# Two-layer transformer with three attention branches and a gated convolutional feed-forward

A Trainium2 kernel in raw Bass, and a series of changes to it. Each change is traced through the code, then its result is given.

The kernel runs `DEPTH` = 2 layers on `x`, held as 16 chunks of 128 features by 256 tokens. The sync engine streams weights into the four slots of `w_raw`; the scalar engine rounds each slot into `w_hi`, the vector engine puts the remainder into `w_lo`, and the tensor engine forms each weight product from three matmuls into the `acc` banks. Attention goes pair by pair over 16 head pairs in three branches, with rotation, masking, exponentials, transposes, values and scaling shared among the engines. Gpsimd supplies the sums of squares of `x`, the reciprocal roots, the cosine products and most low parts of activations. Every order between engines comes from counting semaphores; some are seeded by the vector engine at the start, so that first uses pass.

## The inputs

The reference program's inputs, by name, type and shape:

~~~text
x: float32 [1, 256, 2048]
ln_attn: float32 [2, 2048]
w_in: float32 [2, 2048, 5120]
sink_b: float32 [2, 10]
rpb_c: float32 [2, 10, 15, 31]
mix_gain: float32 [2, 2048]
w_out: float32 [2, 2048, 2048]
ln_ffn: float32 [2, 2048]
w_up: float32 [2, 2048, 11264]
conv_w: float32 [2, 3, 11264]
conv_b: float32 [2, 11264]
w_down: float32 [2, 5632, 2048]
ln_final: float32 [2048]
~~~

## The kernel

This version passes the check below. Parts that the changes do not touch are left out, as marked.

~~~python
from contextlib import ExitStack
import numpy as np
import concourse.bass as bass
from concourse import mybir
P = 128
F32 = mybir.dt.float32
F32R = mybir.dt.float32r
ALU = mybir.AluOpType
ACT = mybir.ActivationFunctionType
DEPTH, D, T, HD, D_FF = 2, 2048, 256, 64, 5632
HA, HB, HC, HKV = 12, 10, 10, 2
WA, WB, WKV, WC = HA * HD, HB * HD, HKV * HD, HC * HD
VCOLS = WA + WKV + WC
EPS = 1e-6
NEG = -1e30
KC = D // P
TT = T // P
NVB = VCOLS // 512
FC = D_FF // P
QUARTERS = 4
FQ = FC // QUARTERS
PA, PB, PC = HA // 2, HB // 2, HC // 2
PAIRS = PA + PB + PC
ROT = 2 * PA + 1 + PB
BRANCHES = ((0, WA), (WA, WB), (WA + WB, WC))
RING = 4
PIECE = 8 * P
PIECE_DOWN = FQ * P
G_V, G_PROJ, G_OUT, G_FFN = 0, 2 * NVB, 2 * NVB + 14, 2 * NVB + 14 + KC // 2
G_UP, G_DOWN = FQ, KC // 4
G_QUARTER = G_UP + G_DOWN
GROUPS = G_FFN + QUARTERS * G_QUARTER
MAIN = G_FFN
R_V, R_PROJ, R_MIX, R_OUT = 0, NVB, NVB + 14, NVB + 14 + KC // 2
R_FFN = R_OUT + KC // 2
R_QUARTER = FQ + KC // 2
ROUNDS = R_FFN + QUARTERS * R_QUARTER
O_LN1, O_MIX, O_LN2, O_CONV, O_SINK = 0, KC, 2 * KC, 3 * KC, 3 * KC + 8 * FC
NPAR = O_SINK + HB
O_COS, O_SIN, O_ROT, O_ID, O_ONE = 0, T, 2 * T, 2 * T + P, 2 * T + 2 * P
O_MASK = 2 * T + 3 * P
NCONST = O_MASK + 3 * TT * T
SEED_SLOT = RING
SEED_ACC = 1
SEED_SCORES = 1
SEED_HEAD = 2
SEED_PAIR = 1
SEED_ROT = 2
SEED_ROT_READ = 1
SEED_PROD = 1
SEED_SQ = 1
def build(nc, xT, w_main, w_up, w_down, bias_c, params, consts, outT):
    with ExitStack() as ctx:
        def sb(name, shape, dt=F32):
            return ctx.enter_context(nc.sbuf_tensor(name, shape, dt))
        def bank(name):
            return ctx.enter_context(nc.psum_tensor(name, [P, 512], F32))
        def sem(name):
            return ctx.enter_context(nc.semaphore(name))
# ... lines 60 to 72 left out
        with nc.sbuf_tensor("bias", [P, HC, TT * T], F32) as bias:
# ... lines 74 to 77 left out
        raw = [sb("raw0", [P, T]), sb("raw1", [P, T])]
        q_sb, k_sb = sb("q_sb", [P, T]), sb("k_sb", [P, T])
        rot_sin, rot_cos = sb("rot_sin", [P, T]), sb("rot_cos", [P, T])
        with nc.sbuf_tensor("s_sb", [P, 2, TT * T], F32) as s_sb:
            pass
        gate, value = sb("gate", [P, T]), sb("value", [P, T])
        silu, prod = sb("silu", [P, T]), sb("prod", [P, T])
        pt_sb = sb("pt_sb", [P, 2, TT * T])
        junk = sb("junk", [P, WA])
        mx, nmx = sb("mx", [P, 4]), sb("nmx", [P, 4])
        den, esink, den_all, rden = (sb(n, [P, 4]) for n in ("den", "esink", "den_all", "rden"))
        branch_ssq, branch_ms, branch_r = (sb(n, [P, 3, TT]) for n in ("branch_ssq", "branch_ms", "branch_r"))
        sq, sq_sum = sb("sq", [P, T]), sb("sq_sum", [P, T])
        ms, r_tok = sb("ms", [P, TT]), sb("r_tok", [P, TT])
        minus_half, zeros = sb("minus_half", [P, TT]), sb("zeros", [P, T])
        diag = sb("diag", [P, TT, P])
        cos, sin = con[:, O_COS:O_COS + T], con[:, O_SIN:O_SIN + T]
        rot_m, ident, ones = (con[:, o:o + P] for o in (O_ROT, O_ID, O_ONE))
        mask_a, mask_b, mask_c = (con[:, O_MASK + b * TT * T:O_MASK + (b + 1) * TT * T] for b in range(3))
        landed = [sem(f"landed{s}") for s in range(RING)]
        x_landed, par_landed, con_landed, bias_landed, stored = (
            sem(n) for n in ("x_landed", "par_landed", "con_landed", "bias_landed", "stored"))
        slot_used, v_tile0, rot_ready, scores_ready, transposed, pv_done, ssq_ready, r_ready, mixt_ready = (
            sem(n) for n in ("slot_used", "v_tile0", "rot_ready", "scores_ready", "transposed", "pv_done",
                             "ssq_ready", "r_ready", "mixt_ready"))
        hi_done, exp_done, pt_ready, h_hi_done, branch_sq, mix_hi_done, affine_done, silu_done, act_hi_done = (
            sem(n) for n in ("hi_done", "exp_done", "pt_ready", "h_hi_done", "branch_sq", "mix_hi_done",
                             "affine_done", "silu_done", "act_hi_done"))
        split_done, rot_read, rot_done, masked, maxed, den_done, recip_done, mixed_done = (
            sem(n) for n in ("split_done", "rot_read", "rot_done", "masked", "maxed", "den_done", "recip_done",
                             "mixed_done"))
        ms_done, diag_done, h_done, branch_ms_done, branch_scaled, tap_done = (
            sem(n) for n in ("ms_done", "diag_done", "h_done", "branch_ms_done", "branch_scaled", "tap_done"))
        cos_done, bias_ready, sq_done, sum_done, r_tok_done, branch_r_done, h_lo_done, prod_done, act_lo_done = (
            sem(n) for n in ("cos_done", "bias_ready", "sq_done", "sum_done", "r_tok_done", "branch_r_done",
                             "h_lo_done", "prod_done", "act_lo_done"))
        half_set, zeros_set, mask_begun = sem("half_set"), sem("zeros_set"), sem("mask_begun")
        acc_free = [sem("acc_free0"), sem("acc_free1")]
        def par_col(l, col):
            return par[:, bass.ds(l * NPAR + col, 1)]
        block = ctx.enter_context(nc.Block())
        @block.sync
        def _(sp):
            sp.dma_start(x[:], xT).then_inc(x_landed, 16)
            def load(g, s, src, cols):
                sp.wait_ge(split_done, RING * g + s + 1)
                sp.dma_start(w_raw[:, s, 0:cols], src).then_inc(landed[s], 16)
            with sp.Fori(0, DEPTH) as l:
                with sp.Fori(0, MAIN) as i:
                    for s in range(RING):
                        load(l * GROUPS + i, s, w_main[bass.ds(l * MAIN + i, 1), s].rearrange("a p c -> (a p) c"), PIECE)
                with sp.Fori(0, QUARTERS) as q:
                    with sp.Fori(0, G_UP) as i:
                        for s in range(RING):
                            load(l * GROUPS + q * G_QUARTER + i + G_FFN, s,
                                 w_up[bass.ds(l * FC + q * FQ + i, 1), s].rearrange("a p c -> (a p) c"), PIECE)
                    with sp.Fori(0, G_DOWN) as i:
                        for s in range(RING):
                            load(l * GROUPS + q * G_QUARTER + i + (G_FFN + G_UP), s,
                                 w_down[bass.ds(l * (QUARTERS * G_DOWN) + q * G_DOWN + i, 1), s].rearrange("a p c -> (a p) c"),
                                 PIECE_DOWN)
            for c in range(0, KC, 4):
                sp.wait_ge(h_done, DEPTH * 2 * KC + c + 4)
                sp.dma_start(outT[:, c:c + 4], h_full[:, c:c + 4]).then_inc(stored, 16)
            sp.wait_ge(stored, 16 * KC // 4)
        @block.tensor
        def _(pe):
            def mm3(out, hi, lo, start, stop, stationary_hi, stationary_lo):
                pe.matmul(out, stationary_hi, hi, start=start, stop=False)
                pe.matmul(out, stationary_hi, lo, start=False, stop=False)
                return pe.matmul(out, stationary_lo, hi, start=False, stop=stop)
            def piece_split(g, s):
                pe.wait_ge(split_done, RING * g + s + (SEED_SLOT + 1))
            def acc_taken(l, rnd, b):
                pe.wait_ge(acc_free[b], l * ROUNDS + rnd + SEED_ACC)
            def chunk(l, g, s0, rnd, b, k_ready=None):
                acc_taken(l, rnd, b)
                for k in range(KC):
                    s, kk = s0 + k // 8, k % 8
                    if kk == 0:
                        piece_split(g, s)
                    if k_ready:
                        k_ready(k)
                    w = slice(kk * P, (kk + 1) * P)
                    last = mm3(acc[b][:, 0:T], h_hi[:, k], h_lo[:, k], k == 0, k == KC - 1, w_hi[s][:, w], w_lo[s][:, w])
                    if kk == 7:
                        last.then_inc(slot_used, 1)
            def norm(n):
                for t in range(TT):
                    last = pe.matmul(aux[:, T + t:T + t + 1], sq_sum[:, t * P:(t + 1) * P], ones[:, 0:1],
                                     start=True, stop=True)
                last.then_inc(ssq_ready, 1)
                for t in range(TT):
                    pe.wait_ge(diag_done, 2 * n + t + 1)
                    last = pe.matmul(aux[:, t * P:(t + 1) * P], ones, diag[:, t], start=True, stop=True)
                last.then_inc(r_ready, 1)
            def rotate(l, i, b):
                pe.wait_ge(acc_free[b], l * ROUNDS + i + (R_PROJ + SEED_ACC + 1))
                pe.wait_ge(rot_read, l * ROT + 2 * i + (b + SEED_ROT_READ))
                pe.matmul(aux[:, 0:T], rot_m, raw[b][:], start=True, stop=True).then_inc(rot_ready, 1)
            def scores(l, pair):
                for hh in range(2):
                    pe.wait_ge(masked, l * (2 * PAIRS) + 2 * pair + (hh - 1 + SEED_HEAD))
                    rows = slice(hh * HD, (hh + 1) * HD)
                    for t in range(TT):
                        last = pe.matmul(scores_ps[hh][:, t * T:(t + 1) * T], q_sb[rows, t * P:(t + 1) * P],
                                         k_sb[rows, :], start=True, stop=True)
                    last.then_inc(scores_ready, 1)
            def transposes(l, pair):
                for hh in range(2):
                    pe.wait_ge(exp_done, l * (2 * PAIRS) + 2 * pair + (hh + 1))
                    pe.wait_ge(pt_ready, l * (2 * PAIRS) + 2 * pair + (hh - 1 + SEED_HEAD))
                    for kb in range(TT):
                        for t in range(TT):
                            last = pe.transpose(pt_ps[hh][:, kb * T + t * P:kb * T + (t + 1) * P],
                                                s_sb[:, hh, t * T + kb * P:t * T + (kb + 1) * P], ident)
                    last.then_inc(transposed, 1)
            def values(l, pair, vcol):
                pe.wait_ge(mixed_done, l * PAIRS + pair + SEED_PAIR)
                for hh in range(2):
                    pe.wait_ge(pt_ready, l * (2 * PAIRS) + 2 * pair + (hh + 1 + SEED_HEAD))
                    for t in range(TT):
                        for kb in range(TT):
                            last = pe.matmul(o_ps[:, (hh * TT + t) * HD:(hh * TT + t + 1) * HD],
                                             pt_sb[:, hh, kb * T + t * P:kb * T + (t + 1) * P],
                                             v[:, kb, bass.ds(vcol + hh * HD, HD)], start=kb == 0, stop=kb == TT - 1)
                last.then_inc(pv_done, 1)
            def mix_t(l, c):
                acc_taken(l, R_MIX + c // 2, c % 2)
                for t in range(TT):
                    last = pe.transpose(acc[c % 2][:, t * P:(t + 1) * P], mixed[:, t, c * P:(c + 1) * P], ident)
                last.then_inc(mixt_ready, 1)
            pe.wait_ge(con_landed, 16)
            with pe.Fori(0, DEPTH) as l:
                lg = l * GROUPS
                pe.wait_ge(sum_done, l * (5 * (KC + 1)) + (KC + 1))
                norm(2 * l)
                with pe.Fori(0, NVB) as blk:
                    for half in range(2):
                        for s in range(RING):
                            piece_split(lg + 2 * blk + half, s)
                            for t in range(TT):
                                if half == 0 and s == 0:
                                    acc_taken(l, blk, t)
                                for kk in range(2):
                                    k = half * 8 + s * 2 + kk
                                    if t == 0:
                                        pe.wait_ge(h_lo_done, l * (2 * KC) + (k + 1))
                                    cols = slice(kk * 512, (kk + 1) * 512)
                                    tok = slice(t * P, (t + 1) * P)
                                    pe.matmul(acc[t][:], h_hi[:, k, tok], w_hi[s][:, cols], start=k == 0, stop=False)
                                    pe.matmul(acc[t][:], h_hi[:, k, tok], w_lo[s][:, cols], start=False, stop=False)
                                    last = pe.matmul(acc[t][:], h_lo[:, k, tok], w_hi[s][:, cols], start=False,
                                                     stop=k == KC - 1)
                                if k == KC - 1 and t == 0:
                                    last.then_inc(v_tile0, 1)
                            last.then_inc(slot_used, 1)
                def step_a(i, pairs_before):
                    chunk(l, lg + i + G_PROJ, 0, i + R_PROJ, 0)
                    if pairs_before >= 1:
                        rotate(l, i - 1, 1)
                    if pairs_before >= 2:
                        transposes(l, i - 2)
                    chunk(l, lg + i + G_PROJ, 2, i + R_PROJ, 1)
                    if pairs_before >= 2:
                        values(l, i - 2, (i - 2) * P)
                    if pairs_before >= 1:
                        pe.wait_ge(rot_done, l * ROT + 2 * i + SEED_ROT)
                        scores(l, i - 1)
                    rotate(l, i, 0)
# ... lines 248 to 269 left out
                def step_c(i):
                    pair, at = PA + PB + i, PA + 3 + i
                    chunk(l, lg + G_PROJ + at, 0, R_PROJ + at, 0)
                    transposes(l, pair - 2)
                    if i == 0:
                        pe.wait_ge(rot_done, l * ROT + ROT + SEED_ROT)
                    else:
                        pe.wait_ge(acc_free[0], l * ROUNDS + (R_PROJ + at + SEED_ACC))
                        pe.wait_ge(acc_free[1], l * ROUNDS + (R_PROJ + at + SEED_ACC))
                    scores(l, pair - 1)
                    chunk(l, lg + G_PROJ + at, 2, R_PROJ + at, 1)
                    values(l, pair - 2, WA if i < 2 else WA + WKV + (i - 2) * P)
# ... lines 282 to 301 left out
                def mix_ready(k):
                    pe.wait_ge(acc_free[k % 2], l * ROUNDS + (R_MIX + k // 2 + SEED_ACC + 1))
                chunk(l, lg + G_OUT, 0, R_OUT, 0, mix_ready)
                chunk(l, lg + G_OUT, 2, R_OUT, 1)
                with pe.Fori(1, KC // 2) as i:
                    chunk(l, lg + i + G_OUT, 0, i + R_OUT, 0)
                    chunk(l, lg + i + G_OUT, 2, i + R_OUT, 1)
                pe.wait_ge(sum_done, l * (5 * (KC + 1)) + 2 * (KC + 1))
                norm(2 * l + 1)
                def h_ready(k):
                    pe.wait_ge(h_lo_done, l * (2 * KC) + (KC + k + 1))
                with pe.Fori(0, QUARTERS) as q:
# ... lines 314 to 319 left out
                    def down(i, first):
                        for s in range(RING):
                            acc_taken(l, r0 + 2 * i + (R_FFN + FQ + s // 2), s % 2)
                            piece_split(g0 + i + (G_FFN + G_UP), s)
                            for k in range(FQ):
                                if first and s == 0:
                                    pe.wait_ge(act_lo_done, l * FC + q * FQ + (k + 1 + SEED_PROD))
                                w = slice(k * P, (k + 1) * P)
                                last = mm3(acc[s % 2][:, 0:T], act_hi[:, k], act_lo[:, k], k == 0, k == FQ - 1,
                                           w_hi[s][:, w], w_lo[s][:, w])
                            last.then_inc(slot_used, 1)
                    down(0, True)
                    with pe.Fori(1, G_DOWN) as i:
                        down(i, False)
            pe.wait_ge(sum_done, DEPTH * 5 * (KC + 1) + (KC + 1))
            norm(2 * DEPTH)
        @block.scalar
        def _(act):
            def hi(g, s, cols=PIECE):
                act.wait_ge(landed[s], 16 * g + 16)
                act.wait_ge(slot_used, RING * g + s + 1)
                act.activation(w_hi[s][:, 0:cols], w_raw[:, s, 0:cols], ACT.Copy).then_inc(hi_done, 1)
            def chunk_ready(g, s):
                act.wait_ge(slot_used, RING * g + s + (SEED_SLOT + 1))
            def norm(n):
                for c in range(KC):
                    act.wait_ge(h_done, n * KC + (c + 1))
                    act.activation(h_hi[:, c], h_full[:, c], ACT.Copy).then_inc(h_hi_done, 1)
            def copy_raw(l, i, b, is_q):
                chunk_ready(l * GROUPS + i + G_PROJ, 1 + 2 * b)
                act.wait_ge(rot_done, l * ROT + 2 * i + (b - 1 + SEED_ROT))
                act.activation(raw[b][:], acc[b][:, 0:T], ACT.Copy,
                               scale=HD ** -0.5 if is_q else 1.0).then_inc(acc_free[b], 1)
            def copy_c(l, i, b):
                chunk_ready(l * GROUPS + (G_PROJ + PA + 3 + i), 1 + 2 * b)
                act.wait_ge(scores_ready, l * (2 * PAIRS) + 2 * (PA + PB + i) + SEED_SCORES)
                act.activation((k_sb if b else q_sb)[:], acc[b][:, 0:T], ACT.Copy,
                               scale=1.0 if b else HD ** -0.5).then_inc(acc_free[b], 1)
            def copy_pt(l, pair):
                for hh in range(2):
                    act.wait_ge(transposed, l * (2 * PAIRS) + 2 * pair + (hh + 1 + SEED_HEAD))
                    act.wait_ge(pv_done, l * PAIRS + pair + SEED_PAIR)
                    act.activation(pt_sb[:, hh], pt_ps[hh][:], ACT.Copy).then_inc(pt_ready, 1)
            def exps(l, pair, sink=None):
                act.wait_ge(recip_done, l * PAIRS + pair + SEED_PAIR)
                for hh in range(2):
# ... lines 366 to 375 left out
            def branch_squares(l, br):
                o, w = BRANCHES[br]
                last_pair = (PA, PA + PB, PAIRS)[br]
                act.wait_ge(mixed_done, l * PAIRS + (last_pair + SEED_PAIR))
                for t in range(TT):
                    act.wait_ge(branch_sq, 3 * TT * l + (TT * br + t + SEED_SQ))
                    act.activation(junk[:, 0:w], mixed[:, t, o:o + w], ACT.Square,
                                   accum_out=branch_ssq[:, br, t:t + 1]).then_inc(branch_sq, 1)
            def mix_hi(l, c):
                act.wait_ge(mixt_ready, l * KC + (c + 1))
                act.activation(h_hi[:, c], acc[c % 2][:, 0:T], ACT.Copy,
                               scale=par_col(l, O_MIX + c)).then_inc(mix_hi_done, 1)
            act.wait_ge(par_landed, 16)
            for s in range(RING):
                hi(0, s)
            with act.Fori(0, DEPTH) as l:
                lg = l * GROUPS
                norm(2 * l)
                with act.Fori(0, NVB) as blk:
                    for s in range(RING):
                        hi(lg + 2 * blk + 1, s)
                    for s in range(RING - 1):
# ... lines 398 to 401 left out
                    act.activation(v[:, 1, bass.ds(blk * 512, 512)], acc[1][:], ACT.Copy).then_inc(acc_free[1], 1)
                def step_a(i, pairs_before):
                    g = lg + i + (G_PROJ + 1)
                    hi(g, 0)
                    hi(g, 1)
                    copy_raw(l, i, 0, True)
                    if pairs_before >= 2:
                        copy_pt(l, i - 2)
                    hi(g, 2)
                    hi(g, 3)
                    copy_raw(l, i, 1, False)
                    if pairs_before >= 1:
                        exps(l, i - 1)
# ... lines 415 to 454 left out
                copy_pt(l, PAIRS - 1)
                for c in range(PA, PA + PB):
                    mix_hi(l, c)
                branch_squares(l, 2)
                for c in range(PA + PB, KC):
                    mix_hi(l, c)
                with act.Fori(0, KC // 2) as i:
                    for s in range(RING):
                        hi(lg + i + (G_OUT + 1), s)
                norm(2 * l + 1)
                with act.Fori(0, QUARTERS) as q:
                    g0 = lg + q * G_QUARTER
                    def up(j, cols):
# ... lines 468 to 473 left out
                        act.activation(gate[:], acc[0][:, 0:T], ACT.Identity,
                                       scale=par[:, bass.ds(col + (O_CONV + 1), 1)],
                                       bias=par[:, bass.ds(col + (O_CONV + 3), 1)]).then_inc(affine_done, 1)
                        hi(g, 2, cols)
                        act.wait_ge(acc_free[0], l * ROUNDS + q * R_QUARTER + j + (R_FFN + SEED_ACC + 1))
# ... lines 479 to 482 left out
                        act.activation(value[:], acc[1][:, 0:T], ACT.Identity,
                                       scale=par[:, bass.ds(col + (O_CONV + 5), 1)],
                                       bias=par[:, bass.ds(col + (O_CONV + 7), 1)]).then_inc(affine_done, 1)
                        act.wait_ge(prod_done, l * FC + f + (SEED_PROD + 1))
                        act.activation(act_hi[:, bass.ds(j, 1)].rearrange("p a t -> p (a t)"), prod[:],
# ... lines 488 to 498 left out
        def _(dve):
            def lo(g, s, cols=PIECE):
                dve.wait_ge(hi_done, RING * g + s + 1)
                dve.tensor_tensor(w_lo[s][:, 0:cols], w_raw[:, s, 0:cols], w_hi[s][:, 0:cols].bitcast(F32),
                                  ALU.subtract).then_inc(split_done, 1)
            def norm(n, gains):
                dve.wait_ge(ssq_ready, n + 1)
                dve.tensor_scalar(ms[:], aux[:, T:T + TT], 1.0 / D, EPS, ALU.mult, ALU.add).then_inc(ms_done, 1)
                dve.wait_ge(r_tok_done, n + 1)
                for t in range(TT):
                    dve.tensor_scalar(diag[:, t], ident, r_tok[:, t:t + 1], None, ALU.mult).then_inc(diag_done, 1)
                dve.wait_ge(r_ready, n + 1)
                for c in range(KC):
                    dve.scalar_tensor_tensor(h_full[:, c], x[:, c], gains(c), aux[:, 0:T], ALU.mult,
                                             ALU.mult).then_inc(h_done, 1)
            def rotated(l, i, b, pair, is_q):
                dve.wait_ge(rot_ready, l * ROT + 2 * i + (b + 1))
                dve.wait_ge(rot_done, l * ROT + 2 * i + (b + SEED_ROT))
                dve.tensor_tensor(rot_sin[:], aux[:, 0:T], sin, ALU.mult).then_inc(rot_read, 1)
                dve.wait_ge(rot_read, l * ROT + 2 * i + (b + SEED_ROT_READ + 1))
                dve.wait_ge(cos_done, l * ROT + 2 * i + (b + 1))
                dve.wait_ge(scores_ready, l * (2 * PAIRS) + 2 * pair + SEED_SCORES)
                dve.tensor_tensor((q_sb if is_q else k_sb)[:], rot_sin[:], rot_cos[:], ALU.add).then_inc(rot_done, 1)
            def mask(l, pair, masks, sink=None):
                for hh in range(2):
                    dve.wait_ge(scores_ready, l * (2 * PAIRS) + 2 * pair + (hh + 1 + SEED_SCORES))
                    dve.wait_ge(transposed, l * (2 * PAIRS) + 2 * pair + (hh - 1 + SEED_HEAD))
                    dve.sem_inc(mask_begun, 1)
                    for t in range(TT):
                        at = slice(t * T, (t + 1) * T)
                        last = dve.tensor_tensor_reduce(s_sb[:, hh, at], scores_ps[hh][:, at], masks[hh][:, at], 1.0,
                                                        -3e38, ALU.add, ALU.max, mx[:, 2 * hh + t:2 * hh + t + 1])
                    last.then_inc(masked, 1)
                    dve.wait_ge(masked, l * (2 * PAIRS) + 2 * pair + (hh + 1 + SEED_HEAD))
                    if sink is None:
                        last = dve.tensor_scalar(nmx[:, 2 * hh:2 * hh + 2], mx[:, 2 * hh:2 * hh + 2], -1.0, None, ALU.mult)
                    else:
                        last = dve.tensor_scalar(nmx[:, 2 * hh:2 * hh + 2], mx[:, 2 * hh:2 * hh + 2],
                                                 par_col(l, O_SINK + 2 * sink + hh), -1.0, ALU.max, ALU.mult)
                    last.then_inc(maxed, 1)
            def recip(l, pair, sink=None):
                dve.wait_ge(exp_done, l * (2 * PAIRS) + 2 * pair + 2)
                total = den
                if sink is not None:
                    dve.tensor_tensor(den_all[:], den[:], esink[:], ALU.add).then_inc(den_done, 1)
                    dve.wait_ge(den_done, PB * l + (sink + 1))
                    total = den_all
                dve.wait_ge(mixed_done, l * PAIRS + pair + SEED_PAIR)
                dve.reciprocal(rden[:], total[:]).then_inc(recip_done, 1)
            def outputs(l, pair):
                dve.wait_ge(recip_done, l * PAIRS + pair + (1 + SEED_PAIR))
                dve.wait_ge(pv_done, l * PAIRS + pair + (1 + SEED_PAIR))
                to = mixed[:, :, bass.ds(pair * P, P)].rearrange("p t (h d) -> p h t d", h=2)
                dve.tensor_tensor(to, o_ps[:, 0:2 * TT * HD].rearrange("p (h t d) -> p h t d", h=2, t=TT),
                                  rden[:].rearrange("p (h t) -> p h t", h=2).unsqueeze(3).to_broadcast([P, 2, TT, HD]),
                                  ALU.mult).then_inc(mixed_done, 1)
            def branch_norm(l, br):
                o, w = BRANCHES[br]
                dve.wait_ge(branch_sq, 3 * TT * l + (TT * br + TT + SEED_SQ))
                dve.tensor_scalar(branch_ms[:, br], branch_ssq[:, br], 1.0 / w, EPS, ALU.mult,
                                  ALU.add).then_inc(branch_ms_done, 1)
                dve.wait_ge(branch_r_done, 3 * l + (br + 1))
                for t in range(TT):
                    last = dve.tensor_scalar(mixed[:, t, o:o + w], mixed[:, t, o:o + w], branch_r[:, br, t:t + 1], None,
                                             ALU.mult)
                last.then_inc(branch_scaled, 1)
            def mix_lo(l, c):
                dve.wait_ge(mix_hi_done, l * KC + (c + 1))
                dve.scalar_tensor_tensor(h_lo[:, c], acc[c % 2][:, 0:T], par_col(l, O_MIX + c),
                                         h_hi[:, c].bitcast(F32), ALU.mult, ALU.subtract).then_inc(acc_free[c % 2], 1)
            def add_to_x(g, s, m, b, squared):
                dve.wait_ge(slot_used, RING * g + s + (SEED_SLOT + 1))
                dve.wait_ge(sq_done, squared)
                xm = x[:, bass.ds(m, 1)].rearrange("p a t -> p (a t)")
                dve.tensor_tensor(xm, acc[b][:, 0:T], xm, ALU.add).then_inc(acc_free[b], 1)
            for s_, n in ((slot_used, SEED_SLOT), (split_done, SEED_SLOT), (acc_free[0], SEED_ACC),
                          (acc_free[1], SEED_ACC), (scores_ready, SEED_SCORES), (transposed, SEED_HEAD),
                          (masked, SEED_HEAD), (pt_ready, SEED_HEAD), (pv_done, SEED_PAIR), (recip_done, SEED_PAIR),
                          (mixed_done, SEED_PAIR), (rot_done, SEED_ROT), (rot_read, SEED_ROT_READ),
                          (prod_done, SEED_PROD), (act_lo_done, SEED_PROD), (branch_sq, SEED_SQ)):
                dve.sem_inc(s_, n)
            dve.wait_ge(con_landed, 16)
            dve.wait_ge(par_landed, 16)
            dve.wait_ge(x_landed, 16)
            for s in range(RING):
                lo(0, s)
            with dve.Fori(0, DEPTH) as l:
                lg = l * GROUPS
                norm(2 * l, lambda c: par_col(l, O_LN1 + c))
                with dve.Fori(0, 2 * NVB) as i:
                    for s in range(RING):
                        lo(lg + i + 1, s)
                masks_a, masks_b = (mask_a, mask_a), (mask_b, mask_b)
                def step_a(i, pairs_before):
                    g = lg + i + (G_PROJ + 1)
                    lo(g, 0)
                    if pairs_before >= 2:
                        recip(l, i - 2)
                    if pairs_before >= 1:
                        rotated(l, i - 1, 1, i - 1, False)
                    lo(g, 1)
                    lo(g, 2)
                    lo(g, 3)
                    if pairs_before >= 2:
                        outputs(l, i - 2)
                    if pairs_before >= 1:
                        mask(l, i - 1, masks_a)
                    rotated(l, i, 0, i, True)
                step_a(0, 0)
                step_a(1, 1)
                with dve.Fori(2, PA) as i:
                    step_a(i, 2)
                g = lg + (G_PROJ + PA + 1)
                lo(g, 0)
                recip(l, PA - 2)
                rotated(l, PA - 1, 1, PA - 1, False)
                lo(g, 1)
                lo(g, 2)
                lo(g, 3)
                outputs(l, PA - 2)
                mask(l, PA - 1, masks_a)
                rotated(l, PA, 0, PA, False)
                rotated(l, PA, 1, PA, True)
                for j in range(1, PB):
                    r = 2 * PA + 1 + j
                    g = lg + (G_PROJ + r // 2 + 1)
                    lo(g, 2 * (r % 2))
                    lo(g, 2 * (r % 2) + 1)
                    recip(l, PA + j - 2, sink=j - 2 if j >= 2 else None)
                    mask(l, PA + j - 1, masks_b, sink=j - 1)
                    rotated(l, r // 2, r % 2, PA + j, True)
                    outputs(l, PA + j - 2)
                for i in range(PC):
                    g = lg + (G_PROJ + PA + 3 + i + 1)
                    pair = PA + PB + i
                    if i == 1:
                        dve.wait_ge(bias_ready, HC * (l + 1))
                    recip(l, pair - 2, sink=PB - 2 + i if i < 2 else None)
                    lo(g, 0)
                    lo(g, 1)
                    if i == 0:
                        mask(l, pair - 1, masks_b, sink=PB - 1)
                    else:
                        mask(l, pair - 1, (bias[:, 2 * i - 2], bias[:, 2 * i - 1]))
                    lo(g, 2)
                    lo(g, 3)
                    outputs(l, pair - 2)
                    if i == 2:
                        branch_norm(l, 0)
                    if i == 4:
                        branch_norm(l, 1)
                recip(l, PAIRS - 2)
                mask(l, PAIRS - 1, (bias[:, HC - 2], bias[:, HC - 1]))
                outputs(l, PAIRS - 2)
                for c in range(PA):
                    mix_lo(l, c)
                recip(l, PAIRS - 1)
                for c in range(PA, PA + 3):
                    mix_lo(l, c)
                outputs(l, PAIRS - 1)
                for c in range(PA + 3, PA + PB):
                    mix_lo(l, c)
                branch_norm(l, 2)
                for c in range(PA + PB, KC):
                    mix_lo(l, c)
                with dve.Fori(0, KC // 2) as i:
                    g = lg + i + G_OUT
# ... lines 666 to 670 left out
                with dve.Fori(0, QUARTERS) as q:
                    g0 = lg + q * G_QUARTER
                    def up(j, cols):
# ... lines 674 to 676 left out
                        for b, u in ((0, gate), (1, value)):
# ... lines 678 to 680 left out
                            dve.scalar_tensor_tensor(u[:, 1:T], acc[b][:, 0:T - 1],
                                                     par[:, bass.ds(col + (O_CONV + 4 * b), 1)], u[:, 1:T],
                                                     ALU.mult, ALU.add).then_inc(tap_done, 1)
                            dve.wait_ge(tap_done, l * (2 * FC) + 2 * f + (b + 1))
                            dve.scalar_tensor_tensor(u[:, 0:T - 1], acc[b][:, 1:T],
                                                     par[:, bass.ds(col + (O_CONV + 4 * b + 2), 1)], u[:, 0:T - 1],
                                                     ALU.mult, ALU.add).then_inc(acc_free[b], 1)
                    with dve.Fori(0, FQ - 1) as j:
                        up(j, PIECE)
                    up(FQ - 1, PIECE_DOWN)
                    def down(i, s):
                        add_to_x(g0 + i + (G_FFN + G_UP), s, 4 * i + s, s % 2,
                                 l * (5 * KC) + q * KC + 4 * i + (KC + s + 1))
# ... lines 694 to 699 left out
                    with dve.If(g0 + (G_FFN + G_QUARTER) < DEPTH * GROUPS):
                        for s in range(RING):
                            lo(g0 + (G_FFN + G_QUARTER), s)
            norm(2 * DEPTH, lambda c: par[:, DEPTH * NPAR + c:DEPTH * NPAR + c + 1])
        @block.gpsimd
        def _(pool):
            pool.dma_start(con[:], consts).then_inc(con_landed, 16)
            pool.dma_start(par[:], params).then_inc(par_landed, 16)
            pool.memset(minus_half[:], -0.5).then_inc(half_set, 1)
            pool.memset(zeros[:], 0.0).then_inc(zeros_set, 1)
            pool.wait_ge(zeros_set, 1)
            def squares_begin():
                pool.tensor_tensor(sq_sum[:], zeros[:], zeros[:], ALU.add).then_inc(sum_done, 1)
            def square(n, c):
                xc = x[:, bass.ds(c, 1)].rearrange("p a t -> p (a t)")
                pool.wait_ge(sum_done, n * (KC + 1) + c + 1)
                pool.tensor_tensor(sq[:], xc, xc, ALU.mult).then_inc(sq_done, 1)
                pool.wait_ge(sq_done, n * KC + c + 1)
                pool.tensor_tensor(sq_sum[:], sq_sum[:], sq[:], ALU.add).then_inc(sum_done, 1)
            def norm(n):
                pool.wait_ge(ms_done, n + 1)
                pool.tensor_tensor(r_tok[:], ms[:], minus_half[:], ALU.pow).then_inc(r_tok_done, 1)
            def h_los(n):
                for c in range(KC):
                    pool.wait_ge(h_hi_done, n * KC + (c + 1))
                    pool.tensor_tensor(h_lo[:, c], h_full[:, c], h_hi[:, c].bitcast(F32),
                                       ALU.subtract).then_inc(h_lo_done, 1)
            def cos_product(l, i, b):
                pool.wait_ge(acc_free[b], l * ROUNDS + i + (R_PROJ + SEED_ACC + 1))
                pool.wait_ge(rot_done, l * ROT + 2 * i + (b + SEED_ROT))
                pool.tensor_tensor(rot_cos[:], raw[b][:], cos, ALU.mult).then_inc(cos_done, 1)
            def branch_rsqrt(l, br):
                pool.wait_ge(branch_ms_done, 3 * l + (br + 1))
                pool.tensor_tensor(branch_r[:, br], branch_ms[:, br], minus_half[:], ALU.pow).then_inc(branch_r_done, 1)
            pool.wait_ge(half_set, 1)
            pool.wait_ge(con_landed, 16)
            pool.wait_ge(x_landed, 16)
            squares_begin()
            for c in range(KC):
                square(0, c)
            with pool.Fori(0, DEPTH) as l:
                pool.dma_start(bias[:], bias_c[bass.ds(l, 1)].rearrange("a p h c -> (a p) h c")).then_inc(bias_landed, 16)
                norm(2 * l)
                h_los(2 * l)
                pool.wait_ge(bias_landed, 16 * l + 16)
                for hc in range(HC):
                    pool.tensor_tensor(bias[:, hc], bias[:, hc], mask_c, ALU.add).then_inc(bias_ready, 1)
                with pool.Fori(0, ROT // 2) as i:
                    cos_product(l, i, 0)
                    cos_product(l, i, 1)
                for br in range(3):
                    branch_rsqrt(l, br)
                pool.wait_ge(ssq_ready, 2 * l + 1)
                squares_begin()
                with pool.Fori(0, KC // 2) as i:
                    for b in range(2):
                        pool.wait_ge(acc_free[b], l * ROUNDS + i + (R_OUT + SEED_ACC + 1))
                        square(5 * l + 1, 2 * i + b)
                norm(2 * l + 1)
                h_los(2 * l + 1)
                with pool.Fori(0, QUARTERS) as q:
                    def ffn(j):
                        f = q * FQ + j
                        pool.wait_ge(silu_done, l * FC + f + 1)
                        pool.wait_ge(acc_free[1], l * ROUNDS + q * R_QUARTER + j + (R_FFN + SEED_ACC + 1))
                        pool.wait_ge(act_lo_done, l * FC + f + SEED_PROD)
                        pool.tensor_tensor(prod[:], silu[:], value[:], ALU.mult).then_inc(prod_done, 1)
                        pool.wait_ge(act_hi_done, l * FC + f + 1)
                        at = bass.ds(j, 1)
                        pool.tensor_tensor(act_lo[:, at].rearrange("p a t -> p (a t)"), prod[:],
                                           act_hi[:, at].rearrange("p a t -> p (a t)").bitcast(F32),
                                           ALU.subtract).then_inc(act_lo_done, 1)
                    with pool.Fori(0, FQ) as j:
                        ffn(j)
                    pool.wait_ge(sum_done, (5 * l + q + 2) * (KC + 1))
                    pool.wait_ge(ssq_ready, 2 * l + 2)
                    squares_begin()
# ... lines 777 to 781 left out
def _constants():
    f32 = np.float32
    inv = (f32(10000.0) ** (-np.arange(0, HD, 2, dtype=f32) / f32(HD))).astype(f32)
    ang = np.arange(T, dtype=f32)[:, None] * inv[None, :]
    four = np.tile(ang.T, (4, 1))
    swap = np.zeros((P, P), f32)
    half = HD // 2
    for base in (0, HD):
        for d in range(half):
            swap[base + half + d, base + d] = -1.0
            swap[base + d, base + half + d] = 1.0
    q, k = np.arange(T)[:, None], np.arange(T)[None, :]
    times = np.zeros((T, T))
    for window, r in ((128, 1), (512, 4), (2048, 16)):
        times += (q % r == k % r) & (np.abs(q // r - k // r) <= window // (2 * r))
    with np.errstate(divide="ignore"):
        m_a = np.where(times > 0, np.log(times), NEG)
    m_b = np.where(np.abs(q - k) <= 128, 0.0, NEG)
    start = np.clip(q % 64 - 8, 0, 64 - 16)
    m_c = np.where((k % 64 >= start) & (k % 64 < start + 16), 0.0, NEG)
    tiled = [m.reshape(TT, P, T).transpose(1, 0, 2).reshape(P, TT * T).astype(f32) for m in (m_a, m_b, m_c)]
    return np.ascontiguousarray(np.concatenate(
        [np.cos(four), np.sin(four), swap, np.eye(P, dtype=f32), np.ones((P, P), f32), *tiled], 1).astype(f32))
def _chunks(w):
    n = w.shape[1] // P
    return w.reshape(2, 8, P, n, P).transpose(3, 0, 2, 1, 4).reshape(n, 2, P, PIECE)
def kernel(**inputs):
# ... lines 809 to 822 left out
        def by_turns(wq, wk):
            return np.stack([_chunks(wq), _chunks(wk)], 1).reshape(-1, P, PIECE)
# ... lines 825 to 855 left out
    args = [nc.dram_tensor(n, v_.shape, F32, kind="ExternalInput").ap() for n, v_ in arrays.items()]
    args.append(nc.dram_tensor("out_y", (P, KC, T), F32, kind="ExternalOutput").ap())
# ... lines 858 to 862 left out
~~~

## The check

Each version is built for the chip and then run in the instruction-level simulator with its race detector on. The run must end, and the outputs must be finite and agree with the reference within bounds. A version can fail by a data race (a PSUM bank conflict among them), a semaphore race, a deadlock, NaN or inf, wrong values, a read of memory that it has not written, or a refusal by the build. The simulator fills memory that was never written with NaN and refuses most reads of bytes that still belong to an earlier tile.

## Change 1, to the kernel above

~~~diff
--- before.py
+++ after.py
@@ -592,8 +592,6 @@
                 def step_a(i, pairs_before):
                     g = lg + i + (G_PROJ + 1)
                     lo(g, 0)
-                    if pairs_before >= 2:
-                        recip(l, i - 2)
                     if pairs_before >= 1:
                         rotated(l, i - 1, 1, i - 1, False)
                     lo(g, 1)
@@ -610,7 +608,6 @@
                     step_a(i, 2)
                 g = lg + (G_PROJ + PA + 1)
                 lo(g, 0)
-                recip(l, PA - 2)
                 rotated(l, PA - 1, 1, PA - 1, False)
                 lo(g, 1)
                 lo(g, 2)
~~~

The change removes the call of `recip` from the vector engine's `step_a` and the call for pair `PA - 2` that follows the `step_a` loop. Two things are to be checked: whether `rden` holds the reciprocals of the right pair whenever `outputs` reads it, and whether `recip_done` reaches every count that `outputs` and `exps` wait for.

`outputs` multiplies `o_ps` by `rden`, which `recip` fills and counts in `recip_done`. `step_a(i, 2)` runs for `i` from 2 to 5 and still calls `outputs(l, i - 2)` for pairs 0 to 3; `outputs(l, PA - 2)` follows for pair 4. The first `recip` left in the vector program is `recip(l, PA + j - 2, ...)` at `j` = 1, for pair 5, behind all five. `rden` would be read before its first write, but the wait in front of that read is met first.

`recip_done` starts at `SEED_PAIR` = 1. In layer 0, `outputs(l, 0)` waits for 0 + 0 + (1 + 1) = 2, and the calls that would add to it stand behind this wait in the same program. The vector engine parks on itself in `step_a(2, 2)`.

The scalar engine passes `exps(l, 0)` at 1 and parks at `exps(l, 1)`, which needs 2. The vector engine has done ten groups of `lo`, so `split_done` is 4 + 40 = 44; the sync engine's next load needs 45. The engines deadlock.

Verdict: it deadlocks.

Result: the version deadlocked.

~~~text
DeadlockException: Deadlock detected!
simulate(): machine quiescent with 10 timeline(s) still parked — deadlock:
  Core 0: DVE waits for an instruction of its own.
  The program has branches, so an instruction said to be still to come may never run.
  Core 0: DVE is stuck at I-5301 (EventSemaphore, just before kernel.py:552): recip_done (Sem133) is 1 and must be >= 2. DVE I-5442 (Reciprocal, kernel.py:547) would add 1, but comes 71 instructions after this wait, on the same engine; 10 more instructions would add to it.
  Core 0: ACT is stuck at I-7239 (FusedRegOps, just before kernel.py:372): recip_done (Sem133) is 1 and must be >= 2. DVE I-5442 (Reciprocal, kernel.py:547) would add 1, but comes 71 instructions after I-5301, where DVE is stuck; 10 more instructions would add to it.
[cut]
~~~

## Change 2, to the kernel above

~~~diff
--- before.py
+++ after.py
@@ -7,6 +7,7 @@
 F32R = mybir.dt.float32r
 ALU = mybir.AluOpType
 ACT = mybir.ActivationFunctionType
+AX = mybir.AxisListType
 DEPTH, D, T, HD, D_FF = 2, 2048, 256, 64, 5632
 HA, HB, HC, HKV = 12, 10, 10, 2
 WA, WB, WKV, WC = HA * HD, HB * HD, HKV * HD, HC * HD
@@ -89,14 +90,16 @@
         branch_ssq, branch_ms, branch_r = (sb(n, [P, 3, TT]) for n in ("branch_ssq", "branch_ms", "branch_r"))
         sq, sq_sum = sb("sq", [P, T]), sb("sq_sum", [P, T])
         ms, r_tok = sb("ms", [P, TT]), sb("r_tok", [P, TT])
+        silu_first = sb("silu_first", [P, TT])
         minus_half, zeros = sb("minus_half", [P, TT]), sb("zeros", [P, T])
         diag = sb("diag", [P, TT, P])
         cos, sin = con[:, O_COS:O_COS + T], con[:, O_SIN:O_SIN + T]
         rot_m, ident, ones = (con[:, o:o + P] for o in (O_ROT, O_ID, O_ONE))
         mask_a, mask_b, mask_c = (con[:, O_MASK + b * TT * T:O_MASK + (b + 1) * TT * T] for b in range(3))
         landed = [sem(f"landed{s}") for s in range(RING)]
-        x_landed, par_landed, con_landed, bias_landed, stored = (
-            sem(n) for n in ("x_landed", "par_landed", "con_landed", "bias_landed", "stored"))
+        x_landed, par_landed, id_landed, con_landed, mask_landed, bias_landed, stored = (
+            sem(n) for n in ("x_landed", "par_landed", "id_landed", "con_landed", "mask_landed", "bias_landed",
+                             "stored"))
         slot_used, v_tile0, rot_ready, scores_ready, transposed, pv_done, ssq_ready, r_ready, mixt_ready = (
             sem(n) for n in ("slot_used", "v_tile0", "rot_ready", "scores_ready", "transposed", "pv_done",
                              "ssq_ready", "r_ready", "mixt_ready"))
@@ -119,6 +122,8 @@
         @block.sync
         def _(sp):
             sp.dma_start(x[:], xT).then_inc(x_landed, 16)
+            sp.dma_start(par[:], params).then_inc(par_landed, 16)
+            sp.dma_start(con[:, O_ID:O_MASK], consts[:, O_ID:O_MASK]).then_inc(id_landed, 16)
             def load(g, s, src, cols):
                 sp.wait_ge(split_done, RING * g + s + 1)
                 sp.dma_start(w_raw[:, s, 0:cols], src).then_inc(landed[s], 16)
@@ -207,7 +212,7 @@
                 for t in range(TT):
                     last = pe.transpose(acc[c % 2][:, t * P:(t + 1) * P], mixed[:, t, c * P:(c + 1) * P], ident)
                 last.then_inc(mixt_ready, 1)
-            pe.wait_ge(con_landed, 16)
+            pe.wait_ge(id_landed, 16)
             with pe.Fori(0, DEPTH) as l:
                 lg = l * GROUPS
                 pe.wait_ge(sum_done, l * (5 * (KC + 1)) + (KC + 1))
@@ -232,6 +237,7 @@
                                 if k == KC - 1 and t == 0:
                                     last.then_inc(v_tile0, 1)
                             last.then_inc(slot_used, 1)
+                pe.wait_ge(con_landed, 16)
                 def step_a(i, pairs_before):
                     chunk(l, lg + i + G_PROJ, 0, i + R_PROJ, 0)
                     if pairs_before >= 1:
@@ -385,9 +391,14 @@
                 act.wait_ge(mixt_ready, l * KC + (c + 1))
                 act.activation(h_hi[:, c], acc[c % 2][:, 0:T], ACT.Copy,
                                scale=par_col(l, O_MIX + c)).then_inc(mix_hi_done, 1)
-            act.wait_ge(par_landed, 16)
+            act.wait_ge(half_set, 1)
+            act.wait_ge(x_landed, 16)
+            for t in range(4):
+                tok = slice(t * T // 4, (t + 1) * T // 4)
+                act.activation(h_full[:, :, tok], x[:, :, tok], ACT.Square).then_inc(sq_done, KC // 4)
             for s in range(RING):
                 hi(0, s)
+            act.wait_ge(par_landed, 16)
             with act.Fori(0, DEPTH) as l:
                 lg = l * GROUPS
                 norm(2 * l)
@@ -458,6 +469,7 @@
                 branch_squares(l, 2)
                 for c in range(PA + PB, KC):
                     mix_hi(l, c)
+                act.activation(silu_first[:], minus_half[:], ACT.Silu)
                 with act.Fori(0, KC // 2) as i:
                     for s in range(RING):
                         hi(lg + i + (G_OUT + 1), s)
@@ -577,9 +589,13 @@
                           (mixed_done, SEED_PAIR), (rot_done, SEED_ROT), (rot_read, SEED_ROT_READ),
                           (prod_done, SEED_PROD), (act_lo_done, SEED_PROD), (branch_sq, SEED_SQ)):
                 dve.sem_inc(s_, n)
-            dve.wait_ge(con_landed, 16)
+            dve.wait_ge(id_landed, 16)
             dve.wait_ge(par_landed, 16)
-            dve.wait_ge(x_landed, 16)
+            for t in range(4):
+                dve.wait_ge(sq_done, (t + 1) * KC // 4)
+                tok = slice(t * T // 4, (t + 1) * T // 4)
+                dve.tensor_reduce(sq_sum[:, tok], h_full[:, :, tok].rearrange("p k t -> p t k"), AX.X,
+                                  ALU.add).then_inc(sum_done, KC // 4 + t // 3)
             for s in range(RING):
                 lo(0, s)
             with dve.Fori(0, DEPTH) as l:
@@ -588,6 +604,8 @@
                 with dve.Fori(0, 2 * NVB) as i:
                     for s in range(RING):
                         lo(lg + i + 1, s)
+                dve.wait_ge(con_landed, 16)
+                dve.wait_ge(mask_landed, 16)
                 masks_a, masks_b = (mask_a, mask_a), (mask_b, mask_b)
                 def step_a(i, pairs_before):
                     g = lg + i + (G_PROJ + 1)
@@ -703,8 +721,6 @@
             norm(2 * DEPTH, lambda c: par[:, DEPTH * NPAR + c:DEPTH * NPAR + c + 1])
         @block.gpsimd
         def _(pool):
-            pool.dma_start(con[:], consts).then_inc(con_landed, 16)
-            pool.dma_start(par[:], params).then_inc(par_landed, 16)
             pool.memset(minus_half[:], -0.5).then_inc(half_set, 1)
             pool.memset(zeros[:], 0.0).then_inc(zeros_set, 1)
             pool.wait_ge(zeros_set, 1)
@@ -732,11 +748,9 @@
                 pool.wait_ge(branch_ms_done, 3 * l + (br + 1))
                 pool.tensor_tensor(branch_r[:, br], branch_ms[:, br], minus_half[:], ALU.pow).then_inc(branch_r_done, 1)
             pool.wait_ge(half_set, 1)
-            pool.wait_ge(con_landed, 16)
             pool.wait_ge(x_landed, 16)
-            squares_begin()
-            for c in range(KC):
-                square(0, c)
+            pool.dma_start(con[:, 0:O_ID], consts[:, 0:O_ID]).then_inc(con_landed, 16)
+            pool.dma_start(con[:, O_MASK:NCONST], consts[:, O_MASK:NCONST]).then_inc(mask_landed, 16)
             with pool.Fori(0, DEPTH) as l:
                 pool.dma_start(bias[:], bias_c[bass.ds(l, 1)].rearrange("a p h c -> (a p) h c")).then_inc(bias_landed, 16)
                 norm(2 * l)
~~~

The change splits the `con` load into three transfers, moves the `par` load to the sync queue, computes the first sum of squares on the scalar and vector engines, and adds an early Silu. Two things are to be checked: whether gpsimd's read of `mask_c` is ordered after the transfer into it, and whether the new increments give `sq_done` and `sum_done` the counts that later waits assume.

`mask_c` lies in `con[:, O_MASK:NCONST]`. Gpsimd issues that transfer and later, on the same queue, the `bias` transfer; it reads `mask_c` after `pool.wait_ge(bias_landed, 16 * l + 16)`. The Trainium skill's page on DMA states that for a gpsimd transfer all 16 engines post the +1, that each consumes its ring in order, and that the +1 lands only after every earlier write from that engine. The 16 of `bias_landed` thus stand behind the mask's writes on every engine, and the read is ordered.

The scalar engine adds 4 x 4 = 16 to `sq_done`; the vector engine waits for 4, 8, 12 and 16. Its reductions add `KC // 4 + t // 3`, that is 4 + 4 + 4 + 5 = 17, to `sum_done`, the `KC + 1` of the tensor engine's first wait. Gpsimd's own calls of `square(0, c)` are gone, so the bases remain 16 and 17. After `ssq_ready` >= 1, `squares_begin` makes `sum_done` 18, which `square(1, 0)` awaits, and its multiply makes `sq_done` 17, the count awaited next.

Verdict: it passes the check.

Result: the version passed the check.

## Change 3, on top of change 2

~~~diff
--- before.py
+++ after.py
@@ -604,8 +604,6 @@
                 with dve.Fori(0, 2 * NVB) as i:
                     for s in range(RING):
                         lo(lg + i + 1, s)
-                dve.wait_ge(con_landed, 16)
-                dve.wait_ge(mask_landed, 16)
                 masks_a, masks_b = (mask_a, mask_a), (mask_b, mask_b)
                 def step_a(i, pairs_before):
                     g = lg + i + (G_PROJ + 1)
@@ -755,6 +753,8 @@
                 pool.dma_start(bias[:], bias_c[bass.ds(l, 1)].rearrange("a p h c -> (a p) h c")).then_inc(bias_landed, 16)
                 norm(2 * l)
                 h_los(2 * l)
+                pool.wait_ge(con_landed, 16)
+                pool.wait_ge(mask_landed, 16)
                 pool.wait_ge(bias_landed, 16 * l + 16)
                 for hc in range(HC):
                     pool.tensor_tensor(bias[:, hc], bias[:, hc], mask_c, ALU.add).then_inc(bias_ready, 1)
@@ -808,8 +808,7 @@
     times = np.zeros((T, T))
     for window, r in ((128, 1), (512, 4), (2048, 16)):
         times += (q % r == k % r) & (np.abs(q // r - k // r) <= window // (2 * r))
-    with np.errstate(divide="ignore"):
-        m_a = np.where(times > 0, np.log(times), NEG)
+    m_a = np.where(times > 0, np.log(np.maximum(times, 1.0)), NEG)
     m_b = np.where(np.abs(q - k) <= 128, 0.0, NEG)
     start = np.clip(q % 64 - 8, 0, 64 - 16)
     m_c = np.where((k % 64 >= start) & (k % 64 < start + 16), 0.0, NEG)
~~~

The change moves the waits on `con_landed` and `mask_landed` from the vector engine to gpsimd, ahead of the `bias` additions, and rewrites the logarithm in `m_a`. Two things are to be checked: whether `rotated` reads `sin` only after the transfer counted by `con_landed`, and whether `mask` reads `mask_a` and `mask_b` only after the transfer counted by `mask_landed`.

`sin` lies in `con[:, 0:O_ID]`, whose transfer adds 16 to `con_landed`. `rotated` reads it after its wait on `rot_ready`, which the tensor engine increments on the matmul in `rotate`. In the version it starts from, the tensor engine passes `pe.wait_ge(con_landed, 16)` ahead of `step_a`, hence ahead of every `rotate`. The read of `sin` stands behind the transfer.

The vector engine's first `mask` is `mask(l, i - 1, masks_a)` in `step_a(1, 1)`. Before it, `step_a(0, 0)` runs `rotated(l, i, 0, i, True)`, which waits for `cos_done` >= 1 in layer 0. Gpsimd's `cos_product(l, i, 0)` supplies that count, and on gpsimd the new wait for `mask_landed` >= 16 and the `HC` = 10 additions come first. Every read of `mask_a` and `mask_b` is thus behind `mask_landed`, through `cos_done`.

The moved waits close no circle: gpsimd issues both transfers before the layer loop, and each adds the 16 awaited. In `m_a`, `times` is 0, 1, 2 or 3, so `np.maximum(times, 1.0)` changes only entries that `np.where` replaces by `NEG`.

Verdict: it passes the check.

Result: the version passed the check.
